# A change to a kernel

A Trainium2 kernel in Tile for eight cores. Each change is traced through the code before it is run; then its result is given, and at the end why.

## The inputs

From the reference program:

~~~python
D_MODEL = 1024
BATCH = 1
SEQ = 512
DEPTH = 1
CHUNK = 64
MEM_LEN = 256
NORM_EPS = 1e-6
GN_EPS = 1e-5
LRU_W = 512
LRU_BLOCKS = 8
LRU_BW = LRU_W // LRU_BLOCKS
CONV_W = 4
LRU_C = 8.0
CA_HEADS = 8
CA_HD = 64
CA_PREV = 8
CA_BAND = (CA_PREV + 1) * CHUNK
REL_CLIP = 128
RET_HEADS = 8
RET_HD = 64
RET_VD = 64
DIFF_HEADS = 4
DIFF_HD = 64
DIFF_VD = 2 * DIFF_HD
Q_BLOCK = 128
MX_HEADS = 4
MX_HD = 128
N_GROUPS = 4
EXP_PER_GROUP = 8
N_EXPERTS = N_GROUPS * EXP_PER_GROUP
TOP_K = 2
D_EXPERT = 512
MOE_BLOCK = 256
N_BRANCH = 4
BRANCH_W = 512
SPLIT_WIDTHS = (
    LRU_W, LRU_W,
    CA_HEADS * CA_HD, CA_HEADS * CA_HD, CA_HEADS * CA_HD,
    RET_HEADS * RET_HD, RET_HEADS * RET_HD, RET_HEADS * RET_VD, RET_HEADS * RET_VD,
    DIFF_HEADS * 2 * DIFF_HD, DIFF_HEADS * 2 * DIFF_HD, DIFF_HEADS * DIFF_VD,
    N_BRANCH * D_MODEL,
)
IN_COLS = sum(SPLIT_WIDTHS)
kernel_name = "hybrid_lru_chunkattn_retention_diffattn_hmoe"
~~~

The reference program's inputs, by name, type and shape, before any split over the cores:

~~~text
x: bfloat16 [1, 512, 1024]
mem: bfloat16 [1, 256, 1024]
norm_mix: bfloat16 [1, 1024]
w_in: bfloat16 [1, 1024, 10240]
conv_w: bfloat16 [1, 4, 512]
conv_b: bfloat16 [1, 512]
lru_wa: bfloat16 [1, 8, 64, 64]
lru_ba: bfloat16 [1, 512]
lru_wx: bfloat16 [1, 8, 64, 64]
lru_bx: bfloat16 [1, 512]
lru_lambda: bfloat16 [1, 512]
ca_rel_bias: bfloat16 [1, 8, 257]
diff_lambda: bfloat16 [1, 4, 64]
diff_subln: bfloat16 [1, 128]
w_branch: bfloat16 [1, 4, 512, 1024]
w_out: bfloat16 [1, 1024, 1024]
norm_mem: bfloat16 [1, 1024]
mem_norm: bfloat16 [1024]
w_mq: bfloat16 [1, 1024, 512]
w_mk: bfloat16 [1, 1024, 512]
w_mv: bfloat16 [1, 1024, 512]
w_mo: bfloat16 [1, 512, 1024]
norm_ffn: bfloat16 [1, 1024]
w_group: bfloat16 [1, 1024, 4]
b_group: bfloat16 [1, 4]
w_router: bfloat16 [1, 1024, 32]
b_router: bfloat16 [1, 32]
w1: bfloat16 [1, 32, 1024, 512]
w3: bfloat16 [1, 32, 1024, 512]
w2: bfloat16 [1, 32, 512, 1024]
final_norm: bfloat16 [1024]
~~~

## The kernel

This version passes the check below. Parts that the changes do not touch are left out, as marked.

~~~python
import numpy as np
import ml_dtypes
import concourse.bass as bass
from concourse import mybir
BF = mybir.dt.bfloat16
FH = mybir.dt.float16
F32 = mybir.dt.float32
U32 = mybir.dt.uint32
ALU = mybir.AluOpType
ACT = mybir.ActivationFunctionType
AX = mybir.AxisListType
ALLC = ("core_a", "core_b", "hbm")
GROUPS = [list(range(8))]
NEG = -1.0e30
CAP = 72
LOW = min(CAP, 64)
PAIR = 128
NXB = -(-(512 - LOW) // LOW)
def input_shard_spec():
    return {
        "conv_w": (None, None, ALLC),
        "conv_b": (None, ALLC),
# ... lines 23 to 52 left out
def kernel(tc, ins, outs):
    nc = tc.nc
    cb_d, pc_d = _consts(nc)
    V, S, G, PE = nc.vector, nc.scalar, nc.gpsimd, nc.tensor
    mm = PE.matmul
    def stt(out, in0, scalar, in1, op0, op1, **kw):
        return V.scalar_tensor_tensor(out, in0, scalar, in1, op0, op1, **kw)
    with tc.sbuf_pool(name="base", bufs=1) as base, \
         tc.sbuf_pool(name="arena", bufs=1) as ar, \
         tc.psum_pool(name="ps", bufs=6) as pp:
        def ps(shape, dt=F32):
            return pp.tile(shape, dt, tag="ps", bufs=6, name="ps")
        def warm(n):
            pw = ps([128, 512])
            for _ in range(n):
                mm(pw[:], wz[:, 0:128], wz[:])
        def T(shape, dt, name):
            return base.tile(shape, dt, name=name)
        KB = 1024
        class Region:
            def __init__(self, start, size):
                self.start, self.end, self.cur = start, start + size, start
            def __call__(self, shape, dt, name, bufs=1, tag=None):
                n = int(np.prod(shape[1:])) * mybir.dt.size(dt)
                n = (n + 31) // 32 * 32
                o = self.cur
                self.cur += n * bufs
                assert self.cur <= self.end, (name, self.cur, self.end)
                return ar.tile(shape, dt, name=name, tag=tag or name, bufs=bufs, offset=o)
        RB = Region(0, 64 * KB)
# ... lines 83 to 90 left out
        def load_up(reg, e, a=None):
            a = a or reg([128, 8, 1024], BF, f"w13_{e}")
            c = reg([128, 4, 1024], BF, f"w2_{e}")
            nc.sync.dma_start(out=a[:, :, 0:512], in_=ins["w1"][0, e].rearrange("(k p) n -> p k n", p=128))
            nc.sync.dma_start(out=a[:, :, 512:1024], in_=ins["w3"][0, e].rearrange("(k p) n -> p k n", p=128))
            ew[e] = (a, c)
        def load_down(e, k0=0, k1=4):
            nc.sync.dma_start(out=ew[e][1][:, k0:k1], in_=ins["w2"][0, e, 128 * k0:128 * k1].rearrange("(k p) n -> p k n", p=128))
        def load_expert(reg, e, a=None):
            load_up(reg, e, a)
            load_down(e)
# ... lines 102 to 113 left out
        dlam = T([128, 4, 64], BF, "dlam")
        mh = T([128, 8], F32, "mh")
        nlam = T([128, 1], F32, "nlam")
        xmy = T([64, 1024], BF, "xmy")
# ... lines 118 to 123 left out
        thr = T([128, 16], F32, "thr")
        it32 = T([128, 96], F32, "it32")
        ith = T([128, 4, CAP], FH, "ith")
        sy = T([128, 8, 3, 64], FH, "sy")
# ... lines 128 to 132 left out
        G_MEM, G_FFN, G_FIN = 0, 8, 16
        CB, CS = 64 * KB, 100 * KB
        if True:
            RX = Region(CB, 16 * KB)
            R1 = Region(CB + 16 * KB, CS - 16 * KB)
            RL = Region(CB, 16 * KB)
            Q = R1
            ET = mybir.EngineType
# ... lines 141 to 161 left out
            V.memset(wz[:], 0.0)
            V.memset(mh[:], -0.5)
            V.memset(onesf[:], 1.0)
            V.memset(junk[:], 1.0)
# ... lines 166 to 193 left out
            frd = nc.dram_tensor("frow_d", [640], BF)
            off = dict(ax=0, ag=512, bq=1024, bk=1536, bv=2048, cq=2560, ck=3072, cv=3584, cg=4096, dq=4608, dk=5120, dv=5632, g=6144)
            def wsl(start, n):
                return ins["w_in"][0, :, bass.ds(start, n)].rearrange("(k p) n -> p k n", p=128)
# ... lines 198 to 204 left out
            def load2(wt, lo, hi):
                nc.sync.dma_start(out=wt[:, :, 0:64], in_=wsl(pid * 64 + off[lo], 64))
                nc.sync.dma_start(out=wt[:, :, 64:128], in_=wsl(pid * 64 + off[hi], 64))
# ... lines 208 to 216 left out
            def rstd_pow(out, ssum, n, eps):
                t = base.tile(list(ssum.shape), F32, tag="rsm", bufs=4, name="rsm")
                V.tensor_scalar(t[:], ssum, 1.0 / n, eps, ALU.mult, ALU.add)
                G.tensor_tensor(out, t[:], mh[0:ssum.shape[0], 0:ssum.shape[1]], ALU.pow)
            xn = RX([128, 4, 1024], FH, "xn")
            ssx = Q([128, 4], F32, "ssx")
            rx = Q([128, 4], F32, "rx")
            for t in range(4):
                if t % 2 == 1:
                    S.activation(xn[:, t], xin[:, t], ACT.Square, accum_out=ssx[:, t:t + 1])
                else:
                    stt(xn[:, t], xin[:, t], 1.0, xin[:, t], ALU.mult, ALU.mult, accum_out=ssx[:, t:t + 1])
            V.tensor_copy(identh[:], ident)
            V.tensor_scalar(id2[:], ident, 2.0, None, ALU.mult)
# ... lines 231 to 281 left out
            def proj(wt):
                p = ps([128, 512])
                for k in range(8):
                    mm(p[:], wt[:, k], hT[:, k], start=(k == 0), stop=(k == 7))
                return p
# ... lines 287 to 289 left out
            def s8(ap):
                return ap.rearrange("p (s c) -> p s c", s=8)
# ... lines 292 to 297 left out
            def params():
                pt = ps([128, 48], BF)
                PE.transpose(pt[:], prow[:], ident[0:48, 0:48])
                V.tensor_copy(prm[:], pt[:])
                V.tensor_scalar(lr[hi64, 6:8], prm[hi64, 30:32], 0.5, None, ALU.mult)
                for j in range(4):
                    V.tensor_scalar(dcw[:, j], ident, prm[:, 25 + j:26 + j], None, ALU.mult)
                V.tensor_scalar(sub8[:], prm[:, 24:25], 0.8, None, ALU.mult)
            nsp = lr[hi64, 5:6]
            sp_ = Q([128, 8], F32, "sp_")
            def lc(i):
                return sp_[hi64, i:i + 1]
            def f_sp0():
                stt(lc(0), lamc[hi64], -1.0, lamc[hi64], ALU.mult, ALU.min)
                S.activation(lc(1), lc(0), ACT.Exp)
                V.tensor_scalar(lr[hi64, 3:4], lamc[hi64], -1.0, 0.0, ALU.mult, ALU.max)
            def f_sp1():
                V.tensor_scalar(lc(2), lc(1), 2.0, None, ALU.add)
                V.reciprocal(lc(3), lc(2))
                stt(lc(4), lc(1), 2.0, lc(3), ALU.mult, ALU.mult)
                S.activation(lc(5), lc(4), ACT.Exp)
                V.tensor_scalar(lc(6), lc(1), 1.0, None, ALU.add)
            def f_sp2():
                V.tensor_tensor(lc(2), lc(6), lc(5), ALU.add)
                V.tensor_tensor(lc(0), lc(6), lc(5), ALU.subtract)
                V.reciprocal(lc(3), lc(2))
                V.tensor_tensor(lc(0), lc(0), lc(3), ALU.mult)
                stt(lc(4), lc(0), 2.0, lc(4), ALU.mult, ALU.add)
            def f_sp3():
                V.tensor_tensor(lr[hi64, 4:5], lc(4), lr[hi64, 3:4], ALU.add)
                V.tensor_scalar(nsp, lr[hi64, 4:5], -4.0, None, ALU.mult)
            def f_p1():
                p = proj(w1t)
                S.copy(xr[hi64, 3:515], p[hi64])
                V.tensor_copy(cq[0:64], p[0:64])
            cgt = Q([128, 4, 64], F32, "cgt")
            cgs = Q([128, 4, 64], F32, "cgs")
            def f_v(t):
                p = ps([128, 320])
                for k in range(8):
                    mm(p[:], hT[:, k, 128 * t:128 * t + 128], wvt[:, k], start=(k == 0), stop=(k == 7))
                if t % 2 == 0:
                    S.copy(vv[:, t], p[:, 0:256])
                else:
                    V.tensor_copy(vv[:, t], p[:, 0:256])
                S.activation(cgt[:, t], p[:, 256:320], ACT.Tanh, scale=0.5)
                stt(cgs[:, t], cgt[:, t], 1.0, p[:, 256:320], ALU.add, ALU.mult)
            def f_conv():
                p = ps([128, 512])
                for j in range(4):
                    mm(p[:], dcw[:, j], xr[:, j:j + 512], start=(j == 0), stop=(j == 3))
                S.activation(xc[hi64], p[hi64], ACT.Identity, bias=prm[hi64, 29:30])
# ... lines 350 to 354 left out
            def f_lru1():
                pr, pi = ps([128, 512]), ps([128, 512])
                mm(pr[:], wlr[:, 0], xc[:])
                mm(pi[:], wlr[:, 1], xc[:])
                S.activation(tr[hi64], pr[hi64], ACT.Tanh, bias=lr[hi64, 6:7], scale=0.5)
                S.activation(ti[hi64], pi[hi64], ACT.Tanh, bias=lr[hi64, 7:8], scale=0.5)
            def f_lru2():
                S.activation(av[hi64], tr[hi64], ACT.Exp, bias=nsp, scale=nsp)
                S.activation(tt_[hi64], tr[hi64], ACT.Tanh, bias=nsp, scale=nsp)
                S.activation(tr[hi64], av[hi64], ACT.Square)
                stt(cv[hi64], ti[hi64], 1.0, xc[hi64], ALU.add, ALU.mult)
            def f_lru3():
                stt(tt_[hi64], tr[hi64], 1.0, tt_[hi64], ALU.add, ALU.mult)
            def f_lru4():
                S.activation(tr[hi64], tt_[hi64], ACT.Sqrt, scale=-0.25)
            def f_lru5():
                V.tensor_tensor(cv2[hi64], cv[hi64], tr[hi64], ALU.mult)
            def f_lru6():
                V.tensor_tensor_scan(hs[hi64], av[hi64], cv2[hi64], 0.0, ALU.mult, ALU.add)
            def f_lru7():
                stt(sy[hi64, :, 0, :], s8(hs[hi64]), 0.5, s8(g1[hi64]), ALU.mult, ALU.mult)
            def f_p2():
                p = proj(w2t)
                V.tensor_copy(xg[hi64], p[hi64])
                S.mul(ck[0:64], p[0:64], 0.125)
                G.tensor_tensor(g1[hi64], xg[hi64], xg[hi64], ALU.mult)
                G.tensor_scalar(g2[hi64], g1[hi64], 0.044715, 1.0, ALU.mult, ALU.add)
                G.tensor_tensor(g1[hi64], g2[hi64], xg[hi64], ALU.mult)
            def f_gelu():
                S.activation(g2[hi64], g1[hi64], ACT.Tanh, scale=0.7978845608028654)
            def f_gelu2():
                stt(g1[hi64], g2[hi64], 1.0, xg[hi64], ALU.add, ALU.mult)
            def f_gate_mm(j):
                p = ps([128, 512])
                for k in range(8):
                    mm(p[:], wgt[:, k, 128 * j:128 * j + 128], hT[:, k], start=(k == 0), stop=(k == 7))
                return p
            def f_gate_act(j, p):
                S.activation(sg[:, :, j, :], s8(p[:]), ACT.Tanh, scale=0.5)
            def f_gate(j):
                f_gate_act(j, f_gate_mm(j))
# ... lines 396 to 401 left out
            def A1(n):
                w, i = tiles[n]
                nk = 128 * (i + 1)
                if i == 3:
                    pos[w] = pp.tile([128, 512], F32, tag="ac", bufs=2, name="ac")
                qt, bl, br = (bq, jrev, brev[:]) if w == 0 else (dq, islope[:], abase)
                sp = ps([128, 512])
                mm(sp[:, 0:nk], qt[:, 128 * i:128 * i + 128], bdk[:, 0:nk], start=True, stop=False)
                mm(sp[:, 0:nk], bl, br[:, 512 - nk:512], start=False, stop=True)
                V.tensor_reduce(sts[n][:, 0:1], sp[:, 0:nk], axis=AX.X, op=ALU.max, negate=True)
                S.activation(pes[n % 3][:, 0:nk], sp[:, 0:nk], ACT.Exp, bias=sts[n][:, 0:1], accum_out=sts[n][:, 1:2])
            def A2(n):
                nk = 128 * (tiles[n][1] + 1)
                V.reciprocal(sts[n][:, 2:3], sts[n][:, 1:2])
                V.tensor_scalar(pns[n % 3][:, 0:nk], pes[n % 3][:, 0:nk], sts[n][:, 2:3], None, ALU.mult)
            def B(n):
                w, i = tiles[n]
                nk = 128 * (i + 1)
                ptp = ps([128, 512], FH)
                for kb in range(i + 1):
                    PE.transpose(ptp[:, 128 * kb:128 * kb + 128], pns[n % 3][:, 128 * kb:128 * kb + 128], identh[:])
                if n in (0, 4, 5, 6):
                    S.copy(pTs[n % 3][:, 0:nk], ptp[:, 0:nk])
                else:
                    V.tensor_copy(pTs[n % 3][:, 0:nk], ptp[:, 0:nk])
            def C(n):
                w, i = tiles[n]
                for kb in range(i + 1):
                    lv = vv[:, kb, 0:128] if w == 0 else vv[:, kb, 128:256]
                    mm(pos[w][:, 128 * i:128 * i + 128], lv, pTs[n % 3][:, 128 * kb:128 * kb + 128], start=(kb == 0), stop=(kb == i))
                if i == 0:
                    if w == 0:
                        S.copy(sy[0:64, :, 0, :], s8(pos[w][0:64]))
                    else:
                        S.copy(sy[:, :, 2, :], s8(pos[w][:]))
# ... lines 437 to 440 left out
            def f_ret1(kb):
                nq = 512 - 128 * kb
                sp = ps([128, 512])
                mm(sp[:, 0:nq], ck[:, 128 * kb:128 * kb + 128], cq[:, 128 * kb:512])
                V.tensor_tensor(sd[:, kb, 0:nq], sp[:, 0:nq], dtab[:, 0:nq], ALU.mult)
            def f_ret2():
# ... lines 447 to 458 left out
                V.tensor_scalar(rct[:], ba[:, :, 1], 1e-5, None, ALU.add)
                G.tensor_tensor(rc[:], rct[:], mh[:, 0:4], ALU.pow)
                return po, ba, rc
            def f_ret2b(po, ba, rc):
                nmr = Q([128, 4], F32, "nmr")
                stt(nmr[:], ba[:, :, 0], -1.0, rc[:], ALU.mult, ALU.mult)
                for i in range(4):
                    V.tensor_scalar(on0[:, i], po[:, i], rc[:, i:i + 1], nmr[:, i:i + 1], ALU.mult, ALU.add)
            def f_ret2c():
                for d in range(2):
                    stt(on[:, :, d], on0[:], 0.5, cgs[:], ALU.mult, ALU.mult)
            def f_ret3():
                ptp = ps([128, 512], FH)
                for i in range(4):
                    PE.transpose(ptp[:, 128 * i:128 * i + 128], on[:, i].rearrange("p a b -> p (a b)"), identh[:])
                V.tensor_copy(sy[:, :, 1, :], s8(ptp[:]))
# ... lines 475 to 478 left out
            def f_mem1():
                S.activation(mT[:].rearrange("p a b -> p (a b)"), memt[:], ACT.Square, accum_out=msm[:, 0:1])
                rstd_pow(msm[:, 1:2], msm[:, 0:1], 1024.0, 1e-6)
                V.tensor_copy(mmf[:], mmem[:])
            def f_mem2a():
                V.tensor_scalar(memn, memt[:], msm[:, 1:2], None, ALU.mult)
            def f_mem2b():
                for kh in range(2):
                    pt = ps([128, 4, 128], FH)
                    for k4 in range(4):
                        PE.transpose(pt[:, k4], memn.rearrange("p (c k) -> p k c", k=8)[:, 4 * kh + k4], identh[:])
                    V.tensor_tensor(mT[:, 4 * kh:4 * kh + 4], pt[:], mmf[:, 4 * kh:4 * kh + 4].unsqueeze(2).to_broadcast([128, 4, 128]), ALU.mult)
            def f_mem3():
                pk = ps([128, 2, 128])
                for k in range(8):
                    mm(pk[:, 0], wmk[:, k], mT[:, k], start=(k == 0), stop=(k == 7))
                for k in range(8):
                    mm(pk[:, 1], mT[:, k], wmv[:, k], start=(k == 0), stop=(k == 7))
                S.copy(skv[:].rearrange("p (a b) -> p a b", a=2), pk[:])
            def f_x():
                pt = ps([128, 8, 64], BF)
                for k in range(8):
                    PE.transpose(pt[:, k], xmy[:, 128 * k:128 * k + 128], ident[0:64, 0:64])
                S.copy(xT[:], pt[:])
            dl = Q([128, 8], F32, "dl")
            dlt = Q([128, 64], F32, "dlt")
            def f_dlam1():
                for i in range(2):
                    stt(dlt[:], dlam[:, 2 * i], 1.0, dlam[:, 2 * i + 1], ALU.mult, ALU.mult, accum_out=dl[:, i:i + 1])
                S.activation(dl[:, 2:4], dl[:, 0:2], ACT.Exp)
            def f_dlam2():
                V.tensor_sub(dl[:, 4:5], dl[:, 3:4], dl[:, 2:3])
                V.tensor_scalar(nlam[:], dl[:, 4:5], 0.2, None, ALU.subtract)
# ... lines 512 to 533 left out
        with tc.collective(replica_groups=GROUPS, shared_outs=[ry[:], rg[:], rkv[:]], sems=3) as cc:
# ... lines 535 to 541 left out
            G.iota(thr[:], pattern=[[LOW, 16]], base=0, channel_multiplier=0, allow_small_or_imprecise_dtypes=True)
            G.iota(it32[:], pattern=[[1, 96]], base=0, channel_multiplier=0, allow_small_or_imprecise_dtypes=True)
            for e in range(4):
                V.tensor_scalar(ith[:, e], it32[:, 0:CAP], -1.0 if e % 2 else 1.0, float(CAP) if e % 2 else 1.0, ALU.mult, ALU.add)
            wmqh = wmq[:].bitcast(FH)
            cc.remote_dma_broadcast_einops(rkv[:], skv[:], remote_sem=s1, repeat="R p c -> S p R c")
# ... lines 548 to 552 left out
            RE = Region(CB, 16 * KB)
            E2 = Region(CB + 40 * KB, 24 * KB)
            R2 = Region(CB + 64 * KB, 27 * KB)
            Q = RE
            load_up(Region(CB + 16 * KB, 24 * KB), 1)
            E3 = Region(0, 24 * KB)
            def fl(t):
                return t[:].rearrange("p a b -> p (a b)")
            def gk(b):
                return rg[:, 2 * b:2 * b + 2].rearrange("p r j c -> p (r j c)")
            ryv = ry[:].rearrange("p (h m) j c -> p h m j c", m=2)
            od = Q([128, 4, 64], F32, "od")
            stt(od[:], ryv[:, :, 1, 2, :], nlam[:], ryv[:, :, 0, 2, :], ALU.mult, ALU.add)
            osq = Q([128, 4, 64], BF, "osq")
            V.tensor_tensor(osq[:], od[:], od[:], ALU.mult)
# ... lines 568 to 573 left out
            pss = pp.tile([64, 4], F32, tag="ac", bufs=2, name="ac")
            def ab(d):
                ds_ = slice(128 * d, 128 * d + 128)
                for r in range(8):
                    mm(pb[:, d], wab[0:64, r, ds_], ry[0:64, r, 0, :], start=(r == 0), stop=(r == 7))
                    mm(pa[:, d], wab[hi64, r, ds_], ry[hi64, r, 0, :], start=(r == 0), stop=(r == 7))
            for d in range(4):
                ab(d)
            for h in range(4):
                mm(pss[:, h:h + 1], osq[:, h], ones[:, 0:1])
            sv = Q([64, 4], F32, "sv")
            rstd_pow(sv[:], pss[:], 128.0, 1e-5)
            for d in range(4, 8):
                ab(d)
            rd = Q([64, 4, 64], F32, "rd")
            V.tensor_tensor(rd[:], ident[0:64, 0:64].unsqueeze(1).to_broadcast([64, 4, 64]), sv[:].unsqueeze(2).to_broadcast([64, 4, 64]), ALU.mult)
            cc.wait_inc(s1, 16, acquire=[rkv[:]])
            cc.wait_inc(s2, 16, acquire=[rg[:]])
            ms.__exit__(None, None, None)
        if True:
            m = [Q([128, 512], F32, f"m{i}") for i in range(4)]
            stt(m[0][:], gk(0), 1.0, fl(pa), ALU.add, ALU.mult)
            stt(m[1][:], gk(1), 1.0, fl(pb), ALU.add, ALU.mult)
            G.tensor_tensor(m[0][:], m[1][:], m[0][:], ALU.add)
            def cproj(d):
                for j in range(4):
                    mm(pc_[:, d], wc[:, j, 128 * d:128 * d + 128], yc[:, j], start=(j == 0), stop=(j == 3))
            for d in range(4):
                cproj(d)
            prd = pp.tile([128, 256], F32, tag="ac", bufs=2, name="ac")
            mm(prd[:], onesf[:], fl(rd))
            for d in range(4, 8):
                cproj(d)
            yd = Q([128, 4, 64], FH, "yd")
            stt(fl(yd), fl(od), sub8[:], prd[:], ALU.mult, ALU.mult)
            pds = [ps([128, 4, 64]) for _ in range(2)]
            for d in range(8):
                for j in range(4):
                    mm(pds[d // 4][:, d % 4], wd[:, j, 128 * d:128 * d + 128], yd[:, j], start=(j == 0), stop=(j == 3))
            po = [pp.tile([128, 4, 64], F32, tag="ac", bufs=2, name="ac") for _ in range(2)]
            warm(4)
            stt(m[2][:], gk(2), 1.0, fl(pc_), ALU.add, ALU.mult)
            mg = Q([128, 8, 64], FH, "mg")
            for hh in range(2):
                c = slice(256 * hh, 256 * hh + 256)
                if hh == 0:
                    V.tensor_add(m[2][:], m[2][:], m[0][:])
                stt(m[3][:, c], gk(3)[:, c], 1.0, fl(pds[hh]), ALU.add, ALU.mult)
                V.tensor_add(fl(mg)[:, c], m[3][:, c], m[2][:, c])
            x1h = Q([128, 8, 64], FH, "x1h")
            Q = R2
            x1 = Q([128, 8, 64], F32, "x1")
            x1l = Q([128, 8, 64], FH, "x1l")
            sq1 = Q([128, 8, 64], BF, "sq1")
            for d in range(8):
                pz = po[d // 4][:, d % 4]
                mm(pz, id2[:], xT[:, d], start=True, stop=False)
                for k in range(8):
                    mm(pz, wout[:, k, 128 * d:128 * d + 128], mg[:, k], start=False, stop=(k == 7))
            S.mul(x1h[:, 0:4], po[0][:], 0.5)
            V.tensor_scalar(x1h[:, 4:8], po[1][:], 0.5, None, ALU.mult)
            S.activation(sq1[:, 0:4], x1h[:, 0:4], ACT.Square)
            S.activation(sq1[:, 4:8], x1h[:, 4:8], ACT.Square)
            V.tensor_scalar(x1[:, 4:8], po[1][:], 0.5, None, ALU.mult)
            V.tensor_scalar(x1[:, 0:4], po[0][:], 0.5, None, ALU.mult)
            V.tensor_tensor(x1l[:], x1[:], x1h[:], ALU.subtract)
            def gain(col):
                return prm[:, col:col + 8].unsqueeze(2).to_broadcast([128, 8, 64])
            def norm_sums(sq):
                pn_ = ps([128, 1])
                for hh in range(2):
                    for d in range(8):
                        mm(pn_[64 * hh:64 * hh + 64, :], sq[:, d], ones[:, 0:1], start=(d == 0), stop=(d == 7))
                return pn_
            pq = ps([128, 4, 64])
            for h in range(4):
                for k in range(8):
                    mm(pq[:, h], wmqh[:, k, 128 * h:128 * h + 128], x1h[:, k], start=(k == 0), stop=(k == 7))
            qm = Q([128, 4, 64], FH, "qm")
            S.mul(qm[:], pq[:], float(128 ** -0.5))
            pn1 = norm_sums(sq1)
            r1 = Q([128, 1], F32, "n1r")
            rstd_pow(r1[:], pn1[:], 1024.0, 1e-6)
            psc = ps([128, 2, 256])
            for h in range(4):
                mm(psc[64 * (h // 2):64 * (h // 2) + 64, h % 2], qm[:, h], rkv[:, 2 * h:2 * h + 2, 0:128])
            sm = Q([128, 8], F32, "sm")
            for hh in range(2):
                V.tensor_reduce(sm[:, hh:hh + 1], psc[:, hh], axis=AX.X, op=ALU.max, negate=True)
                V.tensor_scalar(sm[:, 2 + hh:3 + hh], sm[:, hh:hh + 1], r1[:], None, ALU.mult)
            px = [pp.tile([128, 4, 64], F32, tag="ac", bufs=2, name="ac") for _ in range(2)]
            warm(9)
            pm = Q([128, 2, 256], FH, "pm")
            pmn = Q([128, 2, 256], FH, "pmn")
            for hh in range(2):
                S.activation(pm[:, hh], psc[:, hh], ACT.Exp, bias=sm[:, 2 + hh:3 + hh], scale=r1[:], accum_out=sm[:, 4 + hh:5 + hh])
            ptm = ps([128, 4, 128], FH)
            pmT = Q([128, 4, 128], FH, "pmT")
            for hh in range(2):
                V.reciprocal(sm[:, 6 + hh:7 + hh], sm[:, 4 + hh:5 + hh])
                V.tensor_scalar(pmn[:, hh], pm[:, hh], sm[:, 6 + hh:7 + hh], None, ALU.mult)
                for mb in range(2):
                    PE.transpose(ptm[:, 2 * hh + mb], pmn[:, hh, 128 * mb:128 * mb + 128], identh[:])
            warm(2)
            S.copy(pmT[:, 0:2], ptm[:, 0:2])
            V.tensor_copy(pmT[:, 2:4], ptm[:, 2:4])
            pom = ps([128, 4, 64])
            for h in (0, 2, 1, 3):
                for mb in range(2):
                    mm(pom[:, h], rkv[:, 2 * h + mb, 128:256], pmT[:, 2 * (h % 2) + mb, 64 * (h // 2):64 * (h // 2) + 64], start=(mb == 0), stop=(mb == 1))
            om = Q([128, 4, 64], FH, "om")
            S.copy(om[:], pom[:])
            x2 = Q([128, 8, 64], F32, "x2")
            xh = Q([128, 8, 64], FH, "xh")
            xl = Q([128, 8, 64], FH, "xl")
            xg2 = Q([128, 8, 64], F32, "xg2")
            sq2 = Q([128, 8, 64], BF, "sq2")
            for d in range(8):
                pz = px[d // 4][:, d % 4]
                mm(pz, identh[:], x1h[:, d], start=True, stop=False)
                mm(pz, identh[:], x1l[:, d], start=False, stop=False)
                for k in range(4):
                    mm(pz, wmo[:, k, 128 * d:128 * d + 128], om[:, k], start=False, stop=(k == 3))
            def gainh(col, hh):
                return prm[:, col + 4 * hh:col + 4 * hh + 4].unsqueeze(2).to_broadcast([128, 4, 64])
            a4, b4 = slice(0, 4), slice(4, 8)
            for hh, h4 in enumerate((a4, b4)):
                S.copy(x2[:, h4], px[hh][:])
                S.activation(sq2[:, h4], x2[:, h4], ACT.Square)
            V.tensor_tensor(xh[:, a4], x2[:, a4], gainh(G_FFN, 0), ALU.mult)
            V.tensor_tensor(xg2[:, a4], x2[:, a4], gainh(G_FFN, 0), ALU.mult)
            V.tensor_tensor(xh[:, b4], x2[:, b4], gainh(G_FFN, 1), ALU.mult)
            G.tensor_tensor(xg2[:, b4], x2[:, b4], gainh(G_FFN, 1), ALU.mult)
            V.tensor_tensor(xl[:, a4], xg2[:, a4], xh[:, a4], ALU.subtract)
            pn2 = norm_sums(sq2)
            ptt = ps([128, 4, 128], FH)
            for d in range(8):
                PE.transpose(ptt[64 * (d // 4):64 * (d // 4) + 64, d % 4], xh[:, d], identh[:])
            r2 = Q([128, 1], F32, "n2r")
            rstd_pow(r2[:], pn2[:], 1024.0, 1e-6)
            V.tensor_tensor(xl[:, 4:8], xg2[:, 4:8], xh[:, 4:8], ALU.subtract)
            tSs = [Q([128, 256], FH, f"tS{i}") for i in range(2)]
            for i in range(2):
                S.activation(tSs[i][:], ptt[:].rearrange("p a b -> p (a b)")[:, 256 * i:256 * i + 256], ACT.Copy, scale=r2[:])
            S.copy(ew[1][1][0:1, 0, 0:1], tSs[1][0:1, 0:1])
            nc.sync.dma_start(out=ew[1][1][:, 0, 0:512], in_=ins["w2"][0, 1, 0:128, 0:512])
            plg = ps([128, 36])
            for hh in range(2):
                for d in range(8):
                    mm(plg[64 * hh:64 * hh + 64], xh[:, d], wrt[:, d], start=(d == 0), stop=False)
                for d in range(8):
                    mm(plg[64 * hh:64 * hh + 64], xl[:, d], wrt[:, d], start=False, stop=(d == 7))
            rTs = [Q([128, 8, 256], FH, f"rT{i}") for i in range(2)]
            def rTd(rows, r, d):
                return rTs[d // 2][rows, r, 128 * (d % 2):128 * (d % 2) + 128]
            rW = Q([128, 8, 4], F32, "rW")
            rM = Q([128, 8, 4], BF, "rM")
            stt(lg[:, 0:4], plg[:, 0:4], r2[:], brt[:, 0:4], ALU.mult, ALU.add)
            stt(lg[:, 8:40], plg[:, 4:36], r2[:], brt[:, 4:36], ALU.mult, ALU.add)
            gm = Q([128, 8], F32, "gm")
            gi = Q([128, 8], U32, "gi")
            V.max(gm[:], lg[:, 0:8])
            V.max_index(gi[:], gm[:], lg[:, 0:8])
            ng = Q([128, 4], F32, "ng")
            V.tensor_scalar(ng[:, 0:1], gm[:, 0:1], -1.0, None, ALU.mult)
            ge = Q([128, 4], F32, "ge")
            S.activation(ge[:], lg[:, 0:4], ACT.Exp, bias=ng[:, 0:1], accum_out=ng[:, 1:2])
            gif = Q([128, 1], F32, "gif")
            V.tensor_copy(gif[:], gi[:, 0:1])
            ngm = Q([128, 4], F32, "ngm")
            V.tensor_scalar(ngm[:], it32[:, 0:4], gif[:], NEG, ALU.not_equal, ALU.mult)
            el = Q([128, 4, 8], F32, "el")
            V.tensor_tensor(el[:], lg[:, 8:40].rearrange("p (g e) -> p g e", g=4), ngm[:].unsqueeze(2).to_broadcast([128, 4, 8]), ALU.add)
            em = Q([128, 8], F32, "em")
            ei = Q([128, 8], U32, "ei")
            elf = el[:].rearrange("p g e -> p (g e)")
            V.max(em[:], elf)
            V.max_index(ei[:], em[:], elf)
            wv = Q([128, 6], F32, "wv")
            V.tensor_sub(wv[:, 0:1], em[:, 1:2], em[:, 0:1])
            S.activation(wv[:, 1:2], wv[:, 0:1], ACT.Exp)
            S.activation(junk[:, 0:1], junk[:, 1:2], ACT.Silu)
            eif = Q([128, 2], F32, "eif")
            V.tensor_copy(eif[:], ei[:, 0:2])
            sM = Q([128, 32], BF, "sM")
            sM1 = Q([128, 32], F32, "sM1")
            V.tensor_scalar(sM1[:], it32[:, 0:32], eif[:, 0:1], None, ALU.is_equal)
            stt(sM[:], it32[:, 0:32], eif[:, 1:2], sM1[:], ALU.is_equal, ALU.add)
            V.tensor_copy(ew[1][1][0:1, 0, 512:513], sM[0:1, 0:1])
            nc.sync.dma_start(out=ew[1][1][:, 0, 512:1024], in_=ins["w2"][0, 1, 0:128, 512:1024])
            load_down(1, 1, 4)
            load_up(E2, 2)
            load_up(E3, 3)
            load_down(2)
            for n in (0, 2, 1, 3):
                c = slice(256 * n, 256 * n + 256)
                nc.sync.dma_start(out=ew[3][1][:, :, c], in_=ins["w2"][0, 3, :, c].rearrange("(k p) n -> p k n", p=128))
            stt(wv[:, 2:3], wv[:, 1:2], 1.0, ng[:, 1:2], ALU.add, ALU.mult)
            V.reciprocal(wv[:, 3:4], wv[:, 2:3])
            V.tensor_tensor(wv[:, 4:5], wv[:, 3:4], wv[:, 1:2], ALU.mult)
            sW = Q([128, 32], F32, "sW")
            sW1 = Q([128, 32], F32, "sW1")
            V.tensor_scalar(sW1[:], it32[:, 0:32], eif[:, 0:1], wv[:, 3:4], ALU.is_equal, ALU.mult)
            V.tensor_scalar(sW[:], it32[:, 0:32], eif[:, 1:2], wv[:, 4:5], ALU.is_equal, ALU.mult)
            V.tensor_add(sW[:], sW[:], sW1[:])
            warm(10)
            with tc.collective(replica_groups=GROUPS, shared_outs=[rTs[0][:], rTs[1][:], rM[:], rW[:]], sems=4) as cc:
                s1, s2, s3, s4 = cc.sems
                cc.remote_dma_broadcast_einops(rTs[0][:], tSs[0][:], remote_sem=s1, repeat="R p f -> S p R f")
                cc.remote_dma_broadcast_einops(rM[:], sM[:].rearrange("p (s g) -> p s g", s=8), remote_sem=s2, rearrange="R p S g -> S p R g")
                cc.remote_dma_broadcast_einops(rTs[1][:], tSs[1][:], remote_sem=s4, repeat="R p f -> S p R f")
                cc.remote_dma_broadcast_einops(rW[:], sW[:].rearrange("p (s g) -> p s g", s=8), remote_sem=s3, rearrange="R p S g -> S p R g")
                cc.wait_inc(s2, 16, acquire=[rM[:]])
                cc.wait_inc(s1, 16, acquire=[rTs[0][:]])
                cc.wait_inc(s4, 16, acquire=[rTs[1][:]])
                cc.wait_inc(s3, 16, acquire=[rW[:]])
            Q = Region(24 * KB, 32 * KB)
            R3 = Region(CB + 16 * KB, 24 * KB)
            R4 = Region(CB + 40 * KB, 24 * KB)
            ovf = Region(56 * KB, 8 * KB)([128, 8, 8, 64], FH, "ovf")
            msk = rM
            pcnt = ps([128, 4])
            for r in range(8):
                mm(pcnt[:], blk, msk[:, r], start=(r == 0), stop=(r == 7))
            ppos = ps([128, 8, 4])
            mm(ppos[:], tri, msk[:], start=True, stop=False)
            for r in range(7):
                mm(ppos[:, r + 1:8], blk, msk[:, r].unsqueeze(1).to_broadcast([128, 7 - r, 4]), start=False, stop=(r == 6))
            slot = Q([128, 8, 4], FH, "slot")
            smn = Q([128, 8, 4], FH, "smn")
            cnt = Q([128, 2, 2], F32, "cnt")
            lim = Q([128, 2, 2], F32, "lim")
            oh = Q([128, 8, 4, CAP], FH, "oh")
            xe = Q([128, 8, 4 * CAP], FH, "xe")
            def onehot(o, it, sl, r, rows=slice(0, 128)):
                V.tensor_tensor(o[rows, r], it[rows], sl[rows, r].unsqueeze(2).to_broadcast([rows.stop - rows.start, 4, CAP]), ALU.is_equal)
            psum2 = Q([128, 2], F32, "psum2")
            pq_ = pcnt[:].rearrange("p (a b) -> p a b", a=2)
            V.tensor_copy(cnt[:], pq_)
            V.tensor_tensor(psum2[:], cnt[:, :, 0], cnt[:, :, 1], ALU.add)
            stt(slot[:], ppos[:], 1.0, msk[:], ALU.add, ALU.mult)
            V.tensor_scalar(psum2[:], psum2[:], float(PAIR), float(LOW - CAP), ALU.is_gt, ALU.mult)
            onehot(oh, ith, slot, 0)
            s4 = smn[:].rearrange("p r (a b) -> p r a b", a=2)
            for b in range(2):
                stt(s4[:, :, :, b], slot[:].rearrange("p r (a b) -> p r a b", a=2)[:, :, :, b], float(-CAP),
                    psum2[:].unsqueeze(1).to_broadcast([128, 8, 2]), ALU.add, ALU.is_le)
            V.tensor_tensor(smn[:], smn[:], slot[:], ALU.mult)
            warm(5)
            acc = [ps([128, 4 * CAP]) for _ in range(6)] + [pp.tile([128, 4 * CAP], F32, tag="ac", bufs=2, name="ac") for _ in range(2)]
            def gmm(d, r):
                mm(acc[2 * d][:], rTd(slice(0, 64), r, d), oh[0:64, r].rearrange("p e c -> p (e c)"), start=(r == 0), stop=(r == 7))
                mm(acc[2 * d + 1][:], rTd(hi64, r, d), oh[hi64, r].rearrange("p e c -> p (e c)"), start=(r == 0), stop=(r == 7))
            for r in range(8):
                if r > 0:
                    onehot(oh, ith, smn, r)
                for d in (3, 0, 1):
                    gmm(d, r)
            cex = Q([128, 4], F32, "cex")
            cmx = Q([128, 1], F32, "cmx")
            cge = Q([128, 16], F32, "cge")
            nxf = Q([128, 1], F32, "nxf")
            nxi = Q([128, 1], mybir.dt.int32, "nxi")
            rWh = Q([128, 8, 4], FH, "rWh")
            V.tensor_scalar(lim[:], psum2[:].unsqueeze(2).to_broadcast([128, 2, 2]), float(CAP), None, ALU.add)
            limv = lim[:].rearrange("p a b -> p (a b)")
            V.tensor_tensor(cex[:], cnt[:].rearrange("p a b -> p (a b)"), limv, ALU.subtract)
            V.tensor_reduce(cmx[:], cex[:], axis=AX.X, op=ALU.max)
            V.tensor_scalar(cge[:, 0:NXB], thr[:, 0:NXB], cmx[:], None, ALU.is_lt)
            V.reduce_sum(nxf[:], cge[:, 0:NXB], axis=AX.X)
            V.tensor_copy(nxi[:], nxf[:])
            for d in (3, 0, 1):
                S.copy(xe[:, d], acc[2 * d][:])
                V.tensor_copy(xe[:, 4 + d], acc[2 * d + 1][:])
            for r in range(8):
                gmm(2, r)
            S.copy(xe[:, 2], acc[4][:])
            V.tensor_copy(xe[:, 6], acc[5][:])
            V.tensor_copy(rWh[:], rW[:])
            nx = nc.values_load(nxi[0:1, 0:1], min_val=0, max_val=NXB)
            ot = Q([128, 2, 512], FH, "ot")
            ye = Q([128, 2, 1024], FH, "ye")
            sls = Q([128, 8, CAP], F32, "sls")
            hds = [Q([128, 4, 128], FH, f"hd{i}") for i in range(4)]
            ohw = Q([64, 8, 2, 128], FH, "ohw")
            oht = Q([64, 8, 2, CAP], FH, "oht")
            for e in range(4):
                pad = slice(0, 128 - CAP) if e % 2 else slice(CAP, 128)
                S.copy(hds[e][:, :, pad], wz[:, 0:4 * (128 - CAP)].rearrange("p (f c) -> p f c", f=4))
            yreg = Region(CB + 69 * KB, 4 * KB)
            x2h = Region(CB + 68 * KB, KB)([128, 8, 64], FH, "x2h")
            S.copy(x2h[:], x2[:])
            def hslot(e):
                return hds[e][:, :, 128 - CAP:128] if e % 2 else hds[e][:, :, 0:CAP]
            def f_ohw(o):
                ov_ = o[0:64].rearrange("p r (q z) c -> p r q z c", z=2)
                wv_ = rWh[0:64].rearrange("p r (q z) -> p r q z", z=2)
                def wb_(z):
                    return wv_[:, :, :, z].unsqueeze(3).to_broadcast([64, 8, 2, CAP])
                G.memset(ohw[:, :, :, CAP:128], 0.0)
                G.tensor_tensor(ohw[:, :, :, 0:CAP], ov_[:, :, :, 0], wb_(0), ALU.mult)
                G.tensor_tensor(oht[:], ov_[:, :, :, 1], wb_(1), ALU.mult)
                od_ = ohw[:, :, :, 128 - CAP:128]
                G.tensor_tensor(od_, od_, oht[:], ALU.add)
            def f_ot(q):
                pt = ps([128, 512], FH)
                for r in range(8):
                    PE.transpose(pt[:, 64 * r:64 * r + 64], ohw[:, r, q], identh[0:64, 0:64])
                S.copy(ot[:, q], pt[:])
            def f_hu(e, xe):
                w13 = ew[e][0]
                ph_, pu = ps([128, 4, CAP]), ps([128, 4, CAP])
                cs = slice(e * CAP, e * CAP + CAP)
                for z, pz in ((0, ph_), (512, pu)):
                    for f in range(4):
                        for k in (3, 7, 0, 4, 1, 5, 2, 6):
                            mm(pz[:, f], w13[:, k, z + 128 * f:z + 128 * f + 128], xe[:, k, cs], start=(k == 3), stop=(k == 6))
                sl = sls[:, 4 * (e % 2):4 * (e % 2) + 4]
                S.activation(sl, ph_[:], ACT.Silu)
                V.tensor_tensor(hslot(e), sl, pu[:], ALU.mult)
            yTs = [yreg([128, 8, 128], FH, f"yT{i}") for i in range(2)]
            groups = (0, 4, 2, 6)
            def f_y(q, g):
                d0 = groups[g]
                p = pp.tile([128, 2, 128], F32, tag="ac", bufs=2, name="ac")
                for i in range(2):
                    ds_ = slice(128 * (d0 + i), 128 * (d0 + i) + 128)
                    for e in (2 * q, 2 * q + 1):
                        cs = slice(128 - CAP, 128) if e % 2 else slice(0, CAP)
                        for f in range(4):
                            c = slice(0, 128) if e % 2 == 0 and f == 0 else cs
                            mm(p[:, i, c], ew[e][1][:, f, ds_], hds[e][:, f, c], start=(e % 2 == 0 and f == 0), stop=(e % 2 == 1 and f == 3))
                if g % 2 == 0:
                    S.copy(yTs[q][:, d0:d0 + 2], p[:])
                else:
                    V.tensor_copy(yTs[q][:, d0:d0 + 2], p[:])
            def f_yt(q, g, spare=False):
                d0 = groups[g]
                pt = pp.tile([128, 256], FH, tag="ac", bufs=2, name="ac") if spare else ps([128, 256], FH)
                for i in range(2):
                    PE.transpose(pt[:, 128 * i:128 * i + 128], yTs[q][:, d0 + i], identh[:])
                o = ye[:, q, 128 * d0:128 * d0 + 256]
                if g % 2 == 0:
                    V.tensor_copy(o, pt[:])
                else:
                    S.copy(o, pt[:])
            def f_c(q, d, p):
                mm(p[:], ye[:, q, 128 * d:128 * d + 128], ot[:, q], start=(q == 0), stop=(q == 1))
            def f_experts(oh, xe, emit):
                f_ohw(oh)
                f_hu(0, xe)
                f_hu(1, xe)
                f_hu(2, xe)
                for g in range(4):
                    f_y(0, g)
                f_ot(0)
                f_ot(1)
                for g in range(4):
                    f_yt(0, g)
                f_hu(3, xe)
                pcs = {}
                order = (0, 1, 4, 5, 2, 3, 6, 7)
                def first(d):
                    pcs[d] = pp.tile([128, 512], F32, tag="ac", bufs=2, name="ac") if d == 7 else ps([128, 512])
                    f_c(0, d, pcs[d])
                def second(d):
                    f_c(1, d, pcs[d])
                    out(d)
                def out(d):
                    i = order.index(d)
                    emit(i // 4, i % 4, d, pcs[d][:].rearrange("p (s c) -> p s c", s=8))
                first(0); first(1); first(4)
                f_y(1, 0); f_y(1, 1); f_yt(1, 0)
                f_y(1, 2); f_yt(1, 1)
                f_y(1, 3); f_yt(1, 2)
                second(0); f_c(1, 1, pcs[1]); f_yt(1, 3, spare=True); out(1); second(4)
                for d in (5, 2, 3, 6, 7):
                    first(d); second(d)
                pw = pp.tile([128, 512], F32, tag="ac", bufs=2, name="ac")
                for _ in range(3):
                    mm(pw[:], wz[:, 0:128], wz[:])
            def sched():
                return tc.manual_schedule(engines={ET.SP, ET.Activation, ET.DVE, ET.PE})
            RV = Region(CB, 16 * KB)
            oh2 = RV([128, 8, 4, CAP], FH, "oh2")
            xe2 = RV([128, 8, 4 * CAP], FH, "xe2")
            itx = RV([128, 4, CAP], FH, "itx")
            szs = [RV([128, 8, 4, 64], FH, "sz0"), Region(CB + 64 * KB, 4 * KB)([128, 8, 4, 64], FH, "sz1")]
            mo.__exit__(None, None, None)
            with tc.If(nx > 0, preferred_fallthrough_block=False) as cond:
                for d in range(8):
                    S.copy(ovf[:, d].rearrange("p s c -> p (s c)"), wz[:])
                V.tensor_scalar(itx[:], ith[:], float(LOW), 1000.0, ALU.is_gt, ALU.mult)
                V.tensor_tensor(itx[:], itx[:], ith[:], ALU.add)
                V.tensor_tensor(slot[:], slot[:], limv.unsqueeze(1).to_broadcast([128, 8, 4]), ALU.subtract)
                with tc.For_i(0, nx, 1):
                    for r in range(8):
                        onehot(oh2, itx, slot, r)
                    V.tensor_scalar(slot[:], slot[:], float(LOW), None, ALU.subtract)
                    for d in range(4):
                        a0, a1 = ps([128, 4 * CAP]), ps([128, 4 * CAP])
                        for r in range(8):
                            mm(a0[:], rTd(slice(0, 64), r, d), oh2[0:64, r].rearrange("p e c -> p (e c)"), start=(r == 0), stop=(r == 7))
                            mm(a1[:], rTd(hi64, r, d), oh2[hi64, r].rearrange("p e c -> p (e c)"), start=(r == 0), stop=(r == 7))
                        S.copy(xe2[:, d], a0[:])
                        V.tensor_copy(xe2[:, 4 + d], a1[:])
                    f_experts(oh2, xe2, lambda q, i, d, pv: V.tensor_tensor(ovf[:, d], pv, ovf[:, d], ALU.add))
                with sched():
                    f_experts(oh, xe, lambda q, i, d, pv: V.tensor_tensor(szs[q][:, :, i, :], pv, ovf[:, d], ALU.add))
            with cond.Else():
                def emit(q, i, d, pv):
                    if i % 2 == 0:
                        V.tensor_copy(szs[q][:, :, i, :], pv)
                    else:
                        S.copy(szs[q][:, :, i, :], pv)
                with sched():
                    f_experts(oh, xe, emit)
            mo = sched()
            mo.__enter__()
            rzs = [R3([128, 8, 4, 64], FH, f"rz{i}") for i in range(2)]
            sq3s = [R3([128, 4, 64], BF, f"sq3{i}") for i in range(2)]
            xfs = [R3([128, 4, 64], FH, f"xf{i}") for i in range(2)]
            fSs = [R3([128, 256], FH, f"fS{i}") for i in range(2)]
            r3 = R3([128, 1], F32, "n3r")
            rFs = [R4([128, 8, 256], FH, f"rF{i}") for i in range(2)]
            rR = R4([128, 8, 1], F32, "rR")
            oF = R4([128, 8, 512], BF, "oF")
            def hqj(ap, q):
                return ap.rearrange("p (h q j) c -> p h q j c", h=2, q=2)[:, :, q]
            with tc.collective(replica_groups=GROUPS, shared_outs=[rzs[0][:], rzs[1][:], rFs[0][:], rFs[1][:], rR[:]], sems=5) as cc:
                for q in range(2):
                    cc.remote_dma_broadcast_einops(rzs[q][:], szs[q][:], remote_sem=cc.sems[q], rearrange="R p S d c -> S p R d c")
                pxs = []
                for q in range(2):
                    p = ps([128, 256])
                    mm(p[:], identh[:], hqj(x2h[:], q), start=True, stop=False)
                    pxs.append(p)
                ptfs = [ps([128, 2, 128], FH) for _ in range(2)]
                pn3 = ps([128, 1])
                def f_sum(q, rs):
                    for r in rs:
                        mm(pxs[q][:], identh[:], rzs[q][:, r].rearrange("p d c -> p (d c)"), start=False, stop=(r == 7))
                def f_xf(q):
                    p = pxs[q]
                    V.tensor_tensor(xfs[q][:].rearrange("p (h j) c -> p h j c", h=2), p[:].rearrange("p (h j c) -> p h j c", h=2, j=2),
                                    prm[:, G_FIN:G_FIN + 8].rearrange("p (h q j) -> p h q j", h=2, q=2)[:, :, q].unsqueeze(3).to_broadcast([128, 2, 2, 64]), ALU.mult)
                    S.activation(sq3s[q][:].rearrange("p a b -> p (a b)"), p[:], ACT.Square)
                def f_fin(q):
                    for j in range(2):
                        for h in range(2):
                            PE.transpose(ptfs[q][64 * h:64 * h + 64, j], xfs[q][:, 2 * h + j], identh[:])
                    V.tensor_copy(fSs[q][:], ptfs[q][:].rearrange("p a b -> p (a b)"))
                    cc.remote_dma_broadcast_einops(rFs[q][:], fSs[q][:], remote_sem=cc.sems[2 + q], repeat="R p f -> S p R f")
                cc.wait_inc(cc.sems[0], 16, acquire=[rzs[0][:]])
                cc.wait_inc(cc.sems[1], 16, acquire=[rzs[1][:]])
                f_sum(0, range(8))
                f_xf(0)
                f_sum(1, range(4))
                f_fin(0)
                f_sum(1, range(4, 8))
                f_xf(1)
                f_fin(1)
                for hh in range(2):
                    for q in range(2):
                        for i in range(4):
                            mm(pn3[64 * hh:64 * hh + 64, :], sq3s[q][:, i], ones[:, 0:1], start=(q == 0 and i == 0), stop=(q == 1 and i == 3))
                rstd_pow(r3[:], pn3[:], 1024.0, 1e-6)
                cc.remote_dma_broadcast_einops(rR[:], r3[:], remote_sem=cc.sems[4], repeat="R p f -> S p R f")
                cc.wait_inc(cc.sems[2], 16, acquire=[rFs[0][:]])
                cc.wait_inc(cc.sems[3], 16, acquire=[rFs[1][:]])
                cc.wait_inc(cc.sems[4], 16, acquire=[rR[:]])
            ov = outs[0][0].rearrange("(r p) (h f) -> h p r f", p=64, h=2)
            k = 0
            for r0, r1 in ((0, 2), (2, 5), (5, 8)):
                for r in range(r0, r1):
                    for q in range(2):
                        o = oF[:, r, 256 * q:256 * q + 256]
                        if k % 3 == 2:
                            S.activation(o, rFs[q][:, r], ACT.Copy, scale=rR[:, r])
                        else:
                            V.tensor_scalar(o, rFs[q][:, r], rR[:, r], None, ALU.mult)
                        k += 1
                for h in range(2):
                    nc.sync.dma_start(out=ov[h, :, r0:r1], in_=oF[64 * h:64 * h + 64, r0:r1])
        mo.__exit__(None, None, None)
~~~

## The check

Each version is built for the chip and then run in the instruction-level simulator with its race detector on. The run must end, and the outputs must be finite and agree with the reference within bounds. A version can fail by a data race, a semaphore race, a deadlock, NaN or inf, wrong values, a read of memory that it has not written, or a refusal by the build. The simulator fills memory that was never written with NaN and refuses most reads of bytes that still belong to an earlier tile. Tile gives a tile its slot at its first write; tiles of one tag take their slots in the order in which the code first writes them, while other ready work may be reordered; a deadlock over slots is found when the kernel is built. The race detector takes semaphore waits and drains, with what follows from them, as order. Queue order serves between TensorE's matmuls and transposes, except in the row-tile case below; on another engine it does not order a compute instruction's write after an earlier compute instruction's read, whatever the distance. It also counts as data races, when nothing orders them, two engines on one PSUM bank and 32-partition quadrant, reads included; two matmuls from different row tiles of one tiling mode into one bank and quadrant; and two Pool instructions in which different Q7 cores both read or both write the same 16 partitions, the cores being counted from each operand's start partition. A wait on an engine's compute instruction covers its earlier compute instructions. Most reads of SBUF or PSUM bytes last written under another tensor's name are refused, padding included.

## Change 1, to the kernel above

~~~diff
--- before.py
+++ after.py
@@ -768,20 +768,20 @@
             for n in (0, 2, 1, 3):
                 c = slice(256 * n, 256 * n + 256)
                 nc.sync.dma_start(out=ew[3][1][:, :, c], in_=ins["w2"][0, 3, :, c].rearrange("(k p) n -> p k n", p=128))
-            stt(wv[:, 2:3], wv[:, 1:2], 1.0, ng[:, 1:2], ALU.add, ALU.mult)
-            V.reciprocal(wv[:, 3:4], wv[:, 2:3])
-            V.tensor_tensor(wv[:, 4:5], wv[:, 3:4], wv[:, 1:2], ALU.mult)
             sW = Q([128, 32], F32, "sW")
             sW1 = Q([128, 32], F32, "sW1")
-            V.tensor_scalar(sW1[:], it32[:, 0:32], eif[:, 0:1], wv[:, 3:4], ALU.is_equal, ALU.mult)
-            V.tensor_scalar(sW[:], it32[:, 0:32], eif[:, 1:2], wv[:, 4:5], ALU.is_equal, ALU.mult)
-            V.tensor_add(sW[:], sW[:], sW1[:])
             warm(10)
             with tc.collective(replica_groups=GROUPS, shared_outs=[rTs[0][:], rTs[1][:], rM[:], rW[:]], sems=4) as cc:
                 s1, s2, s3, s4 = cc.sems
                 cc.remote_dma_broadcast_einops(rTs[0][:], tSs[0][:], remote_sem=s1, repeat="R p f -> S p R f")
                 cc.remote_dma_broadcast_einops(rM[:], sM[:].rearrange("p (s g) -> p s g", s=8), remote_sem=s2, rearrange="R p S g -> S p R g")
                 cc.remote_dma_broadcast_einops(rTs[1][:], tSs[1][:], remote_sem=s4, repeat="R p f -> S p R f")
+                G.tensor_scalar(wv[:, 2:3], wv[:, 1:2], 1.0, ng[:, 1:2], ALU.add, ALU.mult)
+                G.tensor_tensor(wv[:, 3:4], it32[:, 1:2], wv[:, 2:3], ALU.divide)
+                G.tensor_tensor(wv[:, 4:5], wv[:, 3:4], wv[:, 1:2], ALU.mult)
+                G.tensor_scalar(sW1[:], it32[:, 0:32], eif[:, 0:1], wv[:, 3:4], ALU.is_equal, ALU.mult)
+                G.tensor_scalar(sW[:], it32[:, 0:32], eif[:, 1:2], wv[:, 4:5], ALU.is_equal, ALU.mult)
+                G.tensor_tensor(sW[:], sW[:], sW1[:], ALU.add)
                 cc.remote_dma_broadcast_einops(rW[:], sW[:].rearrange("p (s g) -> p s g", s=8), remote_sem=s3, rearrange="R p S g -> S p R g")
                 cc.wait_inc(s2, 16, acquire=[rM[:]])
                 cc.wait_inc(s1, 16, acquire=[rTs[0][:]])
@@ -827,7 +827,7 @@
             for r in range(8):
                 if r > 0:
                     onehot(oh, ith, smn, r)
-                for d in (3, 0, 1):
+                for d in (0, 1, 3):
                     gmm(d, r)
             cex = Q([128, 4], F32, "cex")
             cmx = Q([128, 1], F32, "cmx")
@@ -842,7 +842,7 @@
             V.tensor_scalar(cge[:, 0:NXB], thr[:, 0:NXB], cmx[:], None, ALU.is_lt)
             V.reduce_sum(nxf[:], cge[:, 0:NXB], axis=AX.X)
             V.tensor_copy(nxi[:], nxf[:])
-            for d in (3, 0, 1):
+            for d in (0, 1, 3):
                 S.copy(xe[:, d], acc[2 * d][:])
                 V.tensor_copy(xe[:, 4 + d], acc[2 * d + 1][:])
             for r in range(8):
@@ -886,8 +886,8 @@
                 cs = slice(e * CAP, e * CAP + CAP)
                 for z, pz in ((0, ph_), (512, pu)):
                     for f in range(4):
-                        for k in (3, 7, 0, 4, 1, 5, 2, 6):
-                            mm(pz[:, f], w13[:, k, z + 128 * f:z + 128 * f + 128], xe[:, k, cs], start=(k == 3), stop=(k == 6))
+                        for k in (0, 4, 1, 5, 3, 7, 2, 6):
+                            mm(pz[:, f], w13[:, k, z + 128 * f:z + 128 * f + 128], xe[:, k, cs], start=(k == 0), stop=(k == 6))
                 sl = sls[:, 4 * (e % 2):4 * (e % 2) + 4]
                 S.activation(sl, ph_[:], ACT.Silu)
                 V.tensor_tensor(hslot(e), sl, pu[:], ALU.mult)
~~~

### Trace

1. The diff, hunk by hunk.
 - Hunk 1a: removes three Vector instructions on `wv` (columns 2, 3, 4) and three on `sW1`/`sW`. The tiles `sW` and `sW1` keep their place in region R2.
 - Hunk 1b: adds six `G.` instructions in the second collective, after the `rTs[1]` broadcast and before the `rW` broadcast. They touch `wv`, `ng`, `it32`, `eif`, `sW`, `sW1`, all F32 in SBUF.
 - Hunk 2: `gmm` visits d as (0, 1, 3) instead of (3, 0, 1). It touches `acc[0..3]` (tag ps) and `acc[6..7]` (tag ac).
 - Hunk 3: the copies of `acc` into `xe` take the same order.
 - Hunk 4: the k order in `f_hu` becomes (0, 4, 1, 5, 3, 7, 2, 6), with start at k == 0 and stop at k == 6.

2. Arithmetic of the weights. The old `stt(wv[:, 2:3], wv[:, 1:2], 1.0, ng[:, 1:2], ALU.add, ALU.mult)` gives (wv1 + 1) * ng1. The new tensor_scalar applies add 1.0, then mult by the pointer `ng[:, 1:2]`: the same number. The reciprocal becomes `G.tensor_tensor(wv[:, 3:4], it32[:, 1:2], wv[:, 2:3], ALU.divide)`. `it32` comes from an iota with pattern [1, 96], base 0 and channel multiplier 0, so column 1 is 1.0 on every partition. The quotient is 1/wv2, with the numerator in in0. wv2 is at least the group exponent sum, whose largest term is exp(0) = 1, so there is no division by zero. The later mult gives wv4 = wv3 * wv1, as before.

3. Are the operands legal on Pool? All six lie in SBUF: `wv`, `ng`, `eif`, `sW`, `sW1` come from `Q = R2`, `it32` from `T`, so the rule in the Trainium skill's PSUM page that GpSimd cannot touch PSUM is met. `sW1` takes two pointer scalars, `eif[:, 0:1]` and `wv[:, 3:4]`, both F32. The first instruction pairs an immediate with a pointer. The kernel uses `ALU.pow` on Pool in `rstd_pow` and two-op `G.tensor_scalar` in `f_p2`. For divide, is_equal and pointer scalars on Pool the Trainium skill states no ban, and no printed line settles them; this remains the one residual doubt about a build refusal, not a traced fault.

4. Are the inputs written before Pool reads? `wv[:, 1:2]` is written by `S.activation(wv[:, 1:2], wv[:, 0:1], ACT.Exp)`, `ng[:, 1:2]` by the `accum_out` of the `ge` activation, `eif` by `V.tensor_copy(eif[:], ei[:, 0:2])`. All precede the collective in program order under the same tile names, and `plg` fills 128 partitions through rows 0-63 and 64-127. Tile records each as a read after write and emits the cross-engine wait.

5. Does the Pool chain order itself? Six instructions depend in sequence: wv2, wv3, wv4, then sW1 (needs wv3), sW (needs wv4), and the in-place add. The Trainium skill's GPSIMD page warns that consecutive Pool instructions do not synchronise different cores. Here every operand starts at partition 0 and spans 128, so core k reads only partitions 16k to 16k+15 that it wrote itself. No different-core pair meets on a partition group. Within a core the dependences are still tracked through the tiles' accesses, so the semaphores come from Tile. No unordered pair is left here.

6. Does the `rW` broadcast see the final `sW`? Its source is `sW[:].rearrange("p (s g) -> p s g", s=8)`, now last written by Pool's add. The broadcast follows that add in program order and reads the tile, so it carries a dependence on the add's completion. The third collective has the same shape of dependence: `rstd_pow(r3[:], ...)` ends in a Pool pow, and `rR`'s broadcast reads `r3`. The dependence itself, not queue position, orders the pair.

7. Can the collective lock up? Suppose every wait sits on Pool. The s2, s1 and s4 waits need broadcasts of `sM`, `tSs[0]`, `tSs[1]`, none of which reads a Pool result from the new block. Pool's inputs come from Scalar and Vector instructions and, for `it32`, from Pool's own earlier iota, all placed before the collective, and those need nothing from it. The s3 wait follows the `rW` broadcast, which needs only the new chain. The semaphore names and counts of 16 are unchanged, and `s4` is rebound to a view of `smn` only after the block ends. No cycle forms.

8. What waits go with the removed Vector code? Vector no longer waits on Scalar's `wv[:, 1:2]` there, and the next Vector instruction with a shared operand is `V.tensor_copy(cnt[:], pq_)`, which waits on `pcnt`. `rWh` is copied from `rW`, whose acquire is the s3 wait. No later printed line writes `eif`, `ng` or `wv`. In R2, `sW` comes after x1, x1l, sq1, x2, xh, xl, xg2 and the 8 KiB of `rTs`, so it starts beyond CB + 82 KiB. The late overlays end at CB + 73 KiB (`yreg`), so no later tile claims bytes that Pool still reads.

9. The `gmm` order. At r = 0: d = 0 opens acc[0] and acc[1], d = 1 opens acc[2] and acc[3], all tag ps; d = 3 opens acc[6] and acc[7], tag ac. At r = 4 each adds, at r = 7 each stops. acc[4] and acc[5] first open in the later `gmm(2, r)` loop. Within tag ps the first-write order is 0, 1, 2, 3, 4, 5, as allocated; within ac it is 6, 7. Does a slot wait close a loop? acc needs the slots of `pcnt`, `ppos` and the warm tile, freed by `cnt`, `slot` and warm's own matmuls, all before. The ac pair needs `px`, freed by `S.copy(x2[:, h4], px[hh][:])`. No holder waits on a `gmm`.

10. Banks and row tiles in `gmm`. Rows 0-63 go to acc[2d] and rows 64-127 to acc[2d + 1]; two live tiles never share a bank, so no different-row-tile pair meets in one bank, whatever the order of d. Each start clears only its own bank. `rTd` maps d = 0 and 1 to `rTs[0]`, d = 3 to `rTs[1]`; both are acquired before.

11. The `xe` copies. (0, 1, 3) writes `xe[:, 0]`, 1, 3 and 4, 5, 7; then acc[4] and acc[5] fill 2 and 6. All eight blocks are written before `f_hu` reads. Only the order differs.

12. `f_hu` flags. The k list holds eight distinct values; the first is 0 and carries start, the last is 6 and carries stop. A leftover `k == 3` start would have cleared the sums in mid group; the line has `start=(k == 0)`. For f = 0 to 3 the groups run one after another in one bank, of which they use 4 * 72 * 4 = 1152 bytes, so a start clears bits only of finished groups. `f_hu` serves `xe` and `xe2` alike, and in the overflow path `xe2` is filled for all d first.

13. Weighing. No race, cycle, unwritten read or wrong value follows from any step. The riskiest new access is the `rW` broadcast's read of Pool-written `sW`; the tracked dependence on `G.tensor_tensor(sW[:], sW[:], sW1[:], ALU.add)` closes it. The remaining risk is a build refusal of an ALU operation on Pool, which nothing printed supports. The forecast is a pass.

Verdict before the run: it passes the check (chance of passing: 85 in 100).

### Result

The version was refused by the build.

~~~text
AssertionError: tensor_tensor on nc.gpsimd: divide with in0 dt.float32, in1 dt.float32 and out dt.float32 has no Pool-engine datapath: with a floating-point out the Pool engine runs only pow, or add, subtract and mult on floating-point inputs (neuron-cc: NCC_IBIR766 "the Pool engine only supports pow/add/subtract/mult for float TensorTensor", or NCC_IXCG966 / NCC_IXCG083 when in0 is a 32- or 64-bit integer); use nc.vector.tensor_tensor
~~~

## Trying a fix

The build refuses a `tensor_tensor` on `nc.gpsimd` whose operation is divide, with in0, in1 and out all float32: for a floating-point output Pool runs only pow, add, subtract and mult there. Change 1 wrote one such instruction, `G.tensor_tensor(wv[:, 3:4], it32[:, 1:2], wv[:, 2:3], ALU.divide)`, in place of `V.reciprocal`. Step 3 left its legality open. The repair has to supply 1/wv2 on Pool from the permitted operations. `mh` holds -0.5 by `V.memset(mh[:], -0.5)`, so pow gives wv2 to the power -0.5, and its product with itself is 1/wv2. Column 5 of the six-column `wv` is free for the root. Returning to Vector would undo part of the move. The other new `tensor_tensor` lines use mult or add.

~~~diff
--- before.py
+++ after.py
@@ -778,5 +778,6 @@
                 cc.remote_dma_broadcast_einops(rTs[1][:], tSs[1][:], remote_sem=s4, repeat="R p f -> S p R f")
                 G.tensor_scalar(wv[:, 2:3], wv[:, 1:2], 1.0, ng[:, 1:2], ALU.add, ALU.mult)
-                G.tensor_tensor(wv[:, 3:4], it32[:, 1:2], wv[:, 2:3], ALU.divide)
+                G.tensor_tensor(wv[:, 5:6], wv[:, 2:3], mh[:, 0:1], ALU.pow)
+                G.tensor_tensor(wv[:, 3:4], wv[:, 5:6], wv[:, 5:6], ALU.mult)
                 G.tensor_tensor(wv[:, 4:5], wv[:, 3:4], wv[:, 1:2], ALU.mult)
                 G.tensor_scalar(sW1[:], it32[:, 0:32], eif[:, 0:1], wv[:, 3:4], ALU.is_equal, ALU.mult)
~~~

Pow with `mh` on float32 is the form that `rstd_pow` already builds, and mult is on the message's list. The base wv2 is at least 1, so the root is finite, and rounding adds only a few units in the last place. All operands start at partition 0, and no space is added. The main risk is a second refusal hidden behind the first: `is_equal` with two pointer scalars in the two later `G.tensor_scalar` lines. That outweighs any ordering risk. Chance of passing: 77 in 100.

The patched version passed the check.

The run confirms that the build accepts pow, mult and the two `is_equal` lines on Pool, and that the outputs stay within bounds; the patched version was not run on a chip. The patch cures the fault for the check. It keeps the move to Pool and gives up only the single divide, at the price of one more Pool instruction. The reordered `gmm`, `xe` and `f_hu` hunks passed with it, but no run tested them alone.

## Why change 1 failed

The deciding rule comes from the build's message: a Pool `tensor_tensor` with a floating-point output has a short list of operations, and divide is outside it. Before the change the inverse was `V.reciprocal(wv[:, 3:4], wv[:, 2:3])` on Vector, and the printed Pool `tensor_tensor` calls kept to pow and mult (with add in `f_ohw` and on `m[0]`).

On a chip. The build refuses this version, so no program exists and nothing reaches a chip.

The trace in hindsight. Step 3 went wrong. It left divide on Pool as a residual doubt and not a traced fault, and step 13 turned that into a forecast of a pass. An open question was taken as legality, although the step named the very operation that the build refused.

The printed kernel held a sign but not the rule: its visible Pool `tensor_tensor` calls use pow, mult and add only, and `rstd_pow` reaches an inverse root through `ALU.pow` with `mh` where a division might be expected. Divide on Pool was thus an operation that no printed line had used on this engine, and deserved far more weight than a residual doubt. The doubts about is_equal and pointer scalars in `G.tensor_scalar` were not borne out, since the patched version keeps them.

To carry over. When elementwise float work moves from Vector to Pool, check each `tensor_tensor` operation against Pool's own list: with a floating-point out the message allows only pow, or add, subtract and mult on floating-point inputs, so a divide is refused.
